# A change to a kernel

A Trainium2 kernel in raw Bass. Each change is traced through the code before it is run; then its result is given, and at the end why.

## The inputs

From the reference program:

~~~python
D_MODEL = 2048
BATCH = 1
SEQ = 256
DEPTH = 2
DEC_BATCH = 8
DEC_SEQ = 1
PAST_LEN = 2048
PAGE_SIZE = 128
N_EVEN = (DEPTH + 1) // 2
N_ODD = DEPTH // 2
EPS = 1e-6
NEG_INF = -1e30
A_HEADS = 16
A_KV_HEADS = 4
A_GROUP = A_HEADS // A_KV_HEADS
HEAD_DIM = 64
A_WIDTH = A_HEADS * HEAD_DIM
A_KV_WIDTH = A_KV_HEADS * HEAD_DIM
WINDOW = 128
SWA_BLOCK = 128
ROPE_THETA = 10000.0
CONV_DIM = D_MODEL // 2
CONV_W = 3
GLA_HEADS = 4
GLA_WIDTH = D_MODEL // 2
GLA_DV = GLA_WIDTH // GLA_HEADS
GLA_DK = GLA_DV // 2
GLA_K_WIDTH = GLA_HEADS * GLA_DK
GLA_RANK = 16
GLA_TAU = 16.0
GLA_CHUNK = 64
POOL_DIM = D_MODEL // 2
POOL_WINDOWS = (2, 4, 8, 16)
POOL_GROUPS = 4
POOL_GDIM = POOL_DIM // POOL_GROUPS
POOL_BUF = 15
D_FF = -(-8 * D_MODEL // (3 * 256)) * 256
EVEN_IN = A_WIDTH + 2 * A_KV_WIDTH + 3 * CONV_DIM
EVEN_OUT = A_WIDTH + CONV_DIM
ODD_IN = 2 * GLA_K_WIDTH + 2 * GLA_WIDTH + GLA_RANK + POOL_DIM
ODD_OUT = GLA_WIDTH + POOL_DIM
~~~

The reference program's inputs, by name, type and shape:

~~~text
x_prompt: float32 [1, 256, 2048]
x_sample: float32 [8, 1, 2048]
cache_swa_k: float32 [1, 8, 128, 4, 64]
cache_swa_v: float32 [1, 8, 128, 4, 64]
state_conv: float32 [1, 8, 2, 1024]
state_gla: float32 [1, 8, 4, 128, 256]
state_pool: float32 [1, 8, 15, 1024]
norm_mix: float32 [2, 2048]
norm_ffn: float32 [2, 2048]
w_in_even: float32 [1, 2048, 4608]
w_out_even: float32 [1, 2048, 2048]
q_norm: float32 [1, 64]
k_norm: float32 [1, 64]
attn_sinks: float32 [1, 16]
conv_w: float32 [1, 3, 1024]
w_in_odd: float32 [1, 2048, 4112]
w_out_odd: float32 [1, 2048, 2048]
w_alpha_up: float32 [1, 16, 512]
b_alpha: float32 [1, 512]
gla_out_norm: float32 [1, 256]
w_pool: float32 [1, 4, 256, 256]
pool_scale: float32 [1, 1024]
w_gate: float32 [2, 2048, 5632]
w_up: float32 [2, 2048, 5632]
w_down: float32 [2, 5632, 2048]
~~~

## The kernel

This version passes the check below. Parts that the changes do not touch are left out, as marked.

~~~python
from contextlib import ExitStack
import numpy as np
import concourse.bass as bass
from concourse import mybir
F32 = mybir.dt.float32
F32R = mybir.dt.float32r
BF16 = mybir.dt.bfloat16
I32 = mybir.dt.int32
ALU = mybir.AluOpType
ACT = mybir.ActivationFunctionType
AX = mybir.AxisListType.X
P = 128
D = 2048
TP, NB = 256, 8
T = TP + NB
KC = D // P
FF = 5632
FC = FF // P
HD, NH, NKV, GRP = 64, 16, 4, 4
PAST = 2048
EPS = 1e-6
GH, GDK, GDV = 4, 128, 256
# ... lines 23 to 27 left out
RING = 4
AHEAD = 3
IN_UNITS = KC // 2
EVEN_GROUPS = 9
ATT = 31
U_EVEN = 0
U_OUT_E = U_EVEN + EVEN_GROUPS * IN_UNITS
U_FFN0 = U_OUT_E + 4 * IN_UNITS
GU_ITERS = FF // COLS
DN_UNITS = FC // 2
U_DN0 = U_FFN0 + GU_ITERS * 2 * IN_UNITS
U_ODD = U_DN0 + 4 * DN_UNITS
U_OUT_O = U_ODD + 8 * IN_UNITS + 2
# ... lines 41 to 43 left out
G_EVEN = 0
G_OUT_E = G_EVEN + EVEN_GROUPS
G_FFN0 = G_OUT_E + 4
G_DN0 = G_FFN0 + 2 * GU_ITERS
G_ODD = G_DN0 + 4
G_OUT_O = G_ODD + 9
G_FFN1 = G_OUT_O + 4
G_DN1 = G_FFN1 + 2 * GU_ITERS
V_MIX, V_FFN, V_CONV, V_PSC, V_BAL, V_GLA, V_Q, V_K = 0, 32, 64, 88, 96, 100, 102, 103
# ... lines 53 to 68 left out
    half = HD // 2
# ... lines 70 to 92 left out
def decoder_step(nc, a, o):
# ... lines 94 to 97 left out
    with ctx:
# ... lines 99 to 101 left out
        def put(name, shape, at, dt=F32):
            size = 1
            for s in shape[1:]:
                size *= s
            size *= 2 if dt == BF16 else 4
            used[name] = (at, at + size)
            return nc.alloc_sbuf_tensor_at(name, shape, dt, offset=at)
        def after(name):
            return (used[name][1] + 31) // 32 * 32
# ... lines 111 to 116 left out
        hh = put("hh", [P, FC, T], after("wlo"), F32R)
        hl = put("hl", [P, FC, T], after("hh"), F32R)
        sqs = put("sqs", [P, 2, 4, T], after("hl"))
        acc4, sq4 = sqs[:, 0, :, :], sqs[:, 1, :, :]
        gbuf = put("gbuf", [P, 4, T], after("sqs"))
        ubuf = put("ubuf", [P, 4, T], after("gbuf"))
        rstd = put("rstd", [P, T], after("ubuf"))
        seed = put("seed", [P, T], after("rstd"))
        ones = put("ones", [P, P], after("seed"))
        cst = put("cst", [P, C_ALL], after("ones"))
        vec = put("vec", [P, NVEC], after("cst"))
        maskb = put("maskb", [P, 2 * P], after("vec"), BF16)
# ... lines 129 to 135 stand in the diff
        rot = cst[:, C_ROT:C_ROT + P]
        ya, yb = used["hh"][0], used["hl"][0]
        reg_a, end_a = ya + KC * T * 4, used["hh"][1]
        reg_b, end_b = yb + KC * T * 4, used["hl"][1]
# ... lines 140 to 161 left out
        yh, yl = hh, hl
        vtok = put("vtok", [P, 2, 1024], ya)
        oF = put("oF", [P, 8, T], yb)
# ... lines 165 to 173 left out
        zr = put("zr", [16, T], after("attS"))
# ... lines 175 to 187 left out
        ps = ctx.enter_context(nc.psum_tensor("ps", [P, 8, 512], F32))
        psf = ps[:, :, :].rearrange("p b n -> p (b n)")
        raw_full = [sem(f"raw_full{s}") for s in range(RING)]
        raw_up = [sem(f"raw_up{s}") for s in range(RING)]
        hi_done = sem("hi_done")
        lo_done = sem("lo_done")
        units_done = sem("units_done")
        tile_done = sem("tile_done")
        evac_t = sem("evac_t")
        evac_g = sem("evac_g")
# ... lines 198 to 201 left out
        sq_done = sem("sq_done")
        acc_sum = sem("acc_sum")
        acc_done = sem("acc_done")
        ss_done = sem("ss_done")
        std_done = sem("std_done")
# ... lines 207 to 210 left out
        hid_done = sem("hid_done")
# ... lines 212 to 219 left out
        ms_done = sem("ms_done")
# ... lines 221 to 286 left out
        sg_silu = sem("sg_silu")
        oc_ok = sem("oc_ok")
        och = sem("och")
# ... lines 290 to 304 left out
        small_ok = sem("small_ok")
        evac_y = sem("evac_y")
        d_y = [sem("d_y0"), sem("d_y1")]
        def at_turn(eng, i, step, first):
            if i is None:
                return first
            return i * step + first if isinstance(i, int) else eng.snap(i * step + first)
# ... lines 312 to 319 left out
        def split_hi(act, n, i=None, step=0, up=None):
# ... lines 321 to 326 left out
            act.wait_ge(raw_full[n % RING], landed)
            if up is not None:
                act.wait_ge(raw_up[n % RING], up)
            if n >= RING:
                act.wait_ge(units_done, free)
# ... lines 332 to 334 left out
        def split_lo(dve, n, i=None, step=0):
            if beyond(n, i, step):
                return
            dve.wait_ge(hi_done, at_turn(dve, i, step, n + 1))
            for dst, src, hi in zip(pieces(wlo, n, True), pieces(raw, n), pieces(whi, n, True)):
                ins = dve.tensor_tensor(dst, src, hi.bitcast(F32), ALU.subtract)
            ins.then_inc(lo_done, 1)
        block = ctx.enter_context(nc.Block())
        @block.sync
        def _(sp):
# ... lines 345 to 389 left out
            for base in ODD_COLS:
                if base is None:
                    for j in range(2):
                        sp.wait_ge(lo_done, n - RING + 1)
                        sp.dma_start(raw[:, n % RING, :].rearrange("p (k n) -> p k n", k=8),
                                     w_odd[8 * P * j:8 * P * (j + 1), ZR:ZR + P].rearrange("(k p) n -> p k n", p=P)
                                     ).then_inc(raw_full[n % RING], 16)
# ... lines 397 to 414 left out
        def _(pe):
            def unit(n, yhi, ylo, k0, bank, first, last, i=None, step=0, taken=None, single=False):
                pe.wait_ge(lo_done, at_turn(pe, i, step, n + 1))
                s = n % RING
                for t in range(4):
                    if taken is not None and t < 3:
                        pe.wait_ge(evac_t, taken[0] + t)
                    if taken is not None and t == 3:
                        pe.wait_ge(evac_g, taken[1])
                    for kk in range(2):
                        c = kk * COLS + t * P
                        for m, (w, r) in enumerate(((whi, yhi), (whi, ylo), (wlo, yhi))):
                            mm = pe.matmul(ps[:, bank + t, 0:T], w[:, s, c:c + P], r[:, k0 + kk, :],
                                           start=first and kk == 0 and m == 0, stop=last and kk == 1 and m == 2)
                    if single and last and t < 3:
                        mm.then_inc(tile_done, 1)
                mm.then_inc(units_done, 1)
            def norm_sum(m):
                if m == 0:
                    pe.wait_ge(acc_done, 3)
                    chunks = 4
                else:
                    pe.wait_ge(acc_sum, m)
# ... lines 438 to 457 left out
            def kv_T():
                pe.wait_ge(qk_ready, 3)
                pe.wait_ge(evac_g, G_EVEN + 3)
# ... lines 461 to 528 left out
            for u in range(EVEN_GROUPS * IN_UNITS):
# ... lines 530 to 534 left out
                unit(U_EVEN + u, xh, xl, 2 * j, 0, j == 0, j == IN_UNITS - 1, single=True,
                     taken=(3 * g - 2, G_EVEN + g) if g and j == 0 else None)
# ... lines 537 to 545 left out
                i, at = divmod(u - ATT, 4)
# ... lines 547 to 560 left out
            def out_proj(U, G, order, tiles, even):
                with pe.Fori(0, 2, 1) as i:
                    for h in range(2):
                        for j in range(IN_UNITS):
                            if j == 0:
                                pe.wait_ge(evac_g, at_turn(pe, i, 2, G - 1) if h == 0 else at_turn(pe, i, 2, G))
                            if h == 1 and j == 0 and not even:
                                pe.wait_ge(ostd, 1)
                            if even and h == 0 and j in (0, 2):
                                pe.wait_ge(conv_l, 1 + j // 2)
                            if even and h == 0 and j == 3:
                                pe.wait_ge(o_done, 9)
                            if not even and h == 0 and j in (0, 2):
                                pe.wait_ge(pml, 4 + 2 * j)
                            if not even and h == 0 and j in (4, 6):
                                pe.wait_ge(ocl, j // 2 - 1)
                            taken = None
                            if h == 0 and j == 0:
                                taken = (tiles - 2, at_turn(pe, i, 1, G))
                            unit(U + IN_UNITS * h + j, yh, yl, 2 * order[j], 4 * h, j == 0, j == IN_UNITS - 1,
                                 i=i, step=2 * IN_UNITS, taken=taken)
            def ffn(layer, U, G, m):
                def gate_up(i, peeled):
                    for h in range(2):
                        for j in range(IN_UNITS):
                            if j == 0:
                                pe.wait_ge(evac_g, at_turn(pe, i, 2, G - 1 + h))
                            if peeled and h == 0:
                                pe.wait_ge(xl_done, 4 * m + j // 2 + 1)
                            if peeled and h == 1 and j == 0:
                                pe.wait_ge(rstd_done, m + 1)
                            unit(U + IN_UNITS * h + j, xh, xl, 2 * j, 4 * h, j == 0, j == IN_UNITS - 1,
                                 i=i, step=2 * IN_UNITS)
                            if peeled and h == 0 and j == 5:
                                pe.wait_ge(evac_g, G)
                                norm_sum(m)
                gate_up(None, True)
                with pe.Fori(1, GU_ITERS, 1) as i:
# ... lines 599 to 615 stand in the diff
                pe.wait_ge(evac_g, G_ODD + 2)
                pe.wait_ge(d_odd, 16)
                for h in range(GH):
                    mm = pe.matmul(ps[:, 4 + h, 0:T], wup[:, h * P:(h + 1) * P], zr[:, :], start=True, stop=True)
# ... lines 620 to 638 left out
            def v_T(half):
                pe.wait_ge(evac_g, G_ODD + 4 + half)
# ... lines 641 to 660 left out
            def gla_out(h):
# ... lines 662 to 667 left out
                for e in range(2):
                    for n in range(NCH):
                        r, q = CH * (n % 2), n // 2
                        out = ps[:, 4 if n % 2 == 0 else 7, e * P + q * CH:e * P + (q + 1) * CH]
                        c0 = h * GDV + e * P
# ... lines 673 to 713 left out
            def out_sum():
# ... lines 715 to 717 left out
                for h in range(GH):
                    for e in range(2):
                        q = 2 * (h % 2) + e
                        mm = pe.matmul(ps[:, 4 + h, 0:T], ones[:, :], (sq4 if h < 2 else acc4)[:, q, :], start=e == 0, stop=e == 1)
                mm.then_inc(oss, 1)
            tiles_before = 3 * EVEN_GROUPS
            for q, (col, s0) in enumerate(zip(ODD_COLS, ODD_FIRST)):
                G = G_ODD + q
                units = IN_UNITS if col is not None else 2
                for j in range(units):
                    s = s0 + j
# ... lines 729 to 739 stand in the diff
                        if q == 0:
# ... lines 741 to 750 stand in the diff
                    if s == 10:
                        pe.wait_ge(std_done, 3)
                        gate_rank()
                    if s == 20:
# ... lines 755 to 780 left out
        def _(act):
            steps = [0]
            def own(ins):
                steps[0] += 1
                ins.then_inc(ac, 1)
                act.wait_ge(ac, steps[0])
# ... lines 787 to 789 left out
            def norm_prep(m, g, G, base, i=None):
                taken = at_turn(act, i, 2, G + 1)
                added = 3 * m + max(g - 1, 0) if i is None else at_turn(act, i, 1 + g, 3 * m)
                c0 = 4 * g
                if m:
                    act.wait_ge(evac_g, taken)
                else:
                    act.wait_ge(d_x[g], 16)
                if i is not None or g > 1:
                    act.wait_ge(acc_done, added)
                c = c0 if i is None else act.snap(i * 8 + c0)
                for t in range(2 if m == g == 0 else 0, 4):
                    ins = act.activation(xh[:, c0 + t, :] if i is None else xh[:, bass.ds(c + t, 1), :],
                                         x[:, c0 + t, :] if i is None else x[:, bass.ds(c + t, 1), :], ACT.Copy,
                                         scale=vec[:, base + c0 + t:base + c0 + t + 1] if i is None
                                         else vec[:, bass.ds(c + base + t, 1)])
                ins.then_inc(xh_done, 1)
                slot = slice(min(g, 1), min(g, 1) + 1) if i is None or g else bass.ds(i, 1)
                act.activation(sqs[:, slot, :, :].rearrange("p o c t -> p (o c t)"),
                               (x[:, c0:c0 + 4, :] if i is None else x[:, bass.ds(c, 4), :]).rearrange("p c t -> p (c t)"),
                               ACT.Square).then_inc(sq_done, 1)
            def inverse_root(r, v, sums, count):
                own(act.activation(r, sums, ACT.Ln, scale=1.0 / count, bias=eps[:, :]))
                act.activation(r, r, ACT.Exp, scale=-0.5)
                return act.activation(v, sums, ACT.Identity, scale=1.0 / count, bias=eps[:, :])
# ... lines 815 to 820 stand in the diff
                ins = act.activation(xh[:, t, :], x[:, t, :], ACT.Copy, scale=vec[:, V_MIX + t:V_MIX + t + 1])
            ins.then_inc(xh_first, 1)
            split_hi(act, 0)
            norm_prep(0, 0, 0, V_MIX)
            split_hi(act, 1)
            split_hi(act, 2)
            norm_prep(0, 1, 1, V_MIX)
# ... lines 828 to 831 left out
            def exps(i):
# ... lines 833 to 841 left out
                act.activation(small[:, b + 16:b + 20], small[:, b + 8:b + 12], ACT.Exp).then_inc(exp_done, 1)
            def take_pT(i):
# ... lines 844 to 847 left out
                act.activation(pT[:, 0:nkb, :], ps[:, 6:6 + nkb, :], ACT.Copy).then_inc(pT_ok, 1)
            def out_hi(i):
                q, kv, p, r, nk = item(i)
                act.wait_ge(pv_done, i + 1)
                act.activation(yh[r:r + HD, 4 * p:4 * p + 4, q * P:(q + 1) * P],
                               ps[r:r + HD, 6, :].rearrange("p (g t) -> p g t", g=4), ACT.Copy).then_inc(oh_done, 1)
# ... lines 854 to 856 left out
            for u in range(EVEN_GROUPS * IN_UNITS):
# ... lines 858 to 863 left out
                if u == 5:
                    act.wait_ge(ms_done, 2)
                    root(0)
                if u == 14:
                    act.wait_ge(d_cst, 16)
                    act.activation(maskb[:, :], cst[:, C_MASK:C_MASK + 2 * P], ACT.Copy).then_inc(maskb_ok, 1)
                    act.activation(identb[:, :], ident, ACT.Copy).then_inc(maskb_ok, 1)
# ... lines 871 to 876 left out
                if u in (10, 11, 12, 13):
                    r, p = divmod(u - 10, 2)
                    src = a["attn_sinks"][0, 8 * p + 4 * r:8 * p + 4 * r + 4].unsqueeze(1).unsqueeze(2)
                    at = HD * r + 32 * p
                    act.dma_start(sink_col[at:at + 32, :], src.broadcast_to([4, NB, 1])).then_inc(d_sink, 16)
# ... lines 882 to 885 left out
                for q, (c0, nq) in enumerate(((0, 4), (4, 4), (8, 2))):
                    if u == IN_UNITS * q + 7:
                        act.wait_ge(evac_g, G_EVEN + q + 1)
                        if q:
                            act.wait_ge(qnorm, q)
                        act.activation(sq4[:, 0:nq, :], qk[:, c0:c0 + nq, :], ACT.Square).then_inc(qsq, 1)
                    if u == IN_UNITS * q + 9:
                        act.wait_ge(qss, q + 1)
                        inverse_root(ubuf[:, 0:nq, :], sq4[:, 0:nq, :], ps[:, 4:4 + nq, 0:T], HD).then_inc(qstd, 1)
                if u == 30:
                    act.wait_ge(kv_ps, 1)
                    act.activation(vT[:, :, :].rearrange("p q c -> p (q c)"), ps[:, 4, :], ACT.Copy).then_inc(kv_tok, 1)
                if u == 33:
                    act.wait_ge(qk_ready, 3)
                    act.wait_ge(evac_g, G_EVEN + 3)
                    act.dma_start(o_kv[:, 0, :, :], qk[:, 8:10, P:T]).then_inc(d_out, 16)
                    act.dma_start(o_kv[:, 1, :, :], vF[:, :, P:T]).then_inc(d_out, 16)
                for h in range(2):
                    if u == (48, 71)[h]:
                        act.wait_ge(conv_y, h + 1)
                        act.activation(yh[:, 8 + 4 * h:12 + 4 * h, :], gbuf[:, :, :], ACT.Copy).then_inc(conv_h, 1)
                i, at = divmod(u - ATT, 4)
# ... lines 908 to 915 left out
                if u == 64:
                    act.wait_ge(sS_done, 1)
                    act.activation(sT[:, :], ps[:, 4, 0:P], ACT.Copy).then_inc(sT_ok, 1)
                if u == 65:
# ... lines 920 to 922 left out
                    act.activation(small[:, 52:53], small[:, 50:51], ACT.Exp).then_inc(eS_done, 1)
                if u == 67:
                    act.wait_ge(pTS_ps, 1)
                    act.activation(pTS[:, :], ps[:, 6, 0:192], ACT.Copy).then_inc(pTS_ok, 1)
                if u == 69:
                    act.wait_ge(oS_ok, 1)
                    act.activation(yh[:, 0:8, TP:T], prod[:, :].rearrange("p (c b) -> p c b", c=8), ACT.Copy).then_inc(oh_done, 1)
                if u == 70:
                    conv_rows(1)
            def out_proj(U, G, m, base, split_rows):
                with act.Fori(0, 2, 1) as i:
                    for h in range(2):
                        for j in range(IN_UNITS):
                            n = U + IN_UNITS * h + j + AHEAD
                            up = (16 * (h + 1), 32) if split_rows and (j + AHEAD) in ATTN_UNITS else None
                            split_hi(act, n, i=i, step=2 * IN_UNITS, up=up)
                        norm_prep(m, h, G + h, base, i=i)
            def ffn(layer, U, G, m):
                def gate_up(i, peeled):
                    for k in range(2 * IN_UNITS):
# ... lines 943 to 945 left out
                        if k == IN_UNITS - 1:
                            act.wait_ge(evac_g, at_turn(act, i, 2, G + 1))
                            act.activation(gbuf[:, :, :], gbuf[:, :, :], ACT.Silu).then_inc(silu_done, 1)
                    act.wait_ge(h_ready, at_turn(act, i, 1, 11 * layer + 1))
                    dst = hh[:, 0:4, :] if i is None else hh[:, bass.ds(act.snap(i * 4), 4), :]
                    act.activation(dst, ubuf[:, :, :], ACT.Copy).then_inc(hh_done, 1)
# ... lines 952 to 954 left out
                U2, G2 = U + 2 * IN_UNITS * GU_ITERS, G + 2 * GU_ITERS
# ... lines 956 to 962 left out
                for k in range(4 * DN_UNITS):
                    split_hi(act, U2 + k + AHEAD)
                    q, at = divmod(k, DN_UNITS)
                    if q and at == 2:
                        act.wait_ge(evac_g, G2 + q)
# ... lines 968 to 973 left out
            act.wait_ge(evac_g, G_ODD)
            act.wait_ge(units_done, U_ODD)
# ... lines 976 to 994 left out
            def pool_rows(half):
                hs = slice(4 * half, 4 * half + 4)
                act.wait_ge(evac_g, G_ODD + 6 + half)
                act.dma_start(o_pp[:, hs, :], ext[:, :, TP:TP + PB]).then_inc(d_pt[0], 16)
                act.dma_start(o_ps[:, hs, :], pst[:, hs, :]).then_inc(d_pt[1], 16)
            for s in range(U_OUT_O - U_ODD):
# ... lines 1001 to 1006 left out
                if s == 12:
                    own(act.activation(sq4[:, :, :], sq4[:, :, :], ACT.Exp, scale=-1.0))
                    act.activation(sq4[:, :, :], sq4[:, :, :], ACT.Ln, bias=ones[:, 0:1]).then_inc(ln_ok, 1)
                if s == 15:
                    act.wait_ge(b_ok, 1)
                    act.activation(acc4[:, :, :], gbuf[:, :, :], ACT.Exp, scale=1.0 / 16)
                    act.activation(sq4[:, :, :], gbuf[:, :, :], ACT.Exp, scale=-1.0 / 16).then_inc(eb_ok, 1)
# ... lines 1014 to 1053 left out
                for half in range(2):
                    if s == 42 + 8 * half:
                        pool_rows(half)
                    if 44 + 8 * half <= s < 48 + 8 * half:
                        c = 4 * half + s - 44 - 8 * half
# ... lines 1059 to 1070 stand in the diff
                if s == 57:
# ... lines 1072 to 1077 stand in the diff
            out_proj(U_OUT_O, G_OUT_O, 3, V_FFN + KC, False)
            act.wait_ge(d_go[0], 32)
            act.wait_ge(d_go[1], 32)
            act.wait_ge(d_gso[0], 64)
            act.wait_ge(d_gso[1], 64)
# ... lines 1083 to 1098 left out
        def _(dve):
            steps = [0]
            def own(ins):
                steps[0] += 1
                ins.then_inc(dv, 1)
                dve.wait_ge(dv, steps[0])
            def norm_rest(r, c0, base, i=None):
                dve.wait_ge(xh_done, at_turn(dve, i, 2, r + 1))
                if r == 0:
                    dve.wait_ge(d_x[0], 16)
                c = c0 if i is None else dve.snap(i * 8 + c0)
                for t in range(2 if r == 0 else 0, 4):
                    at = slice(c0 + t, c0 + t + 1) if i is None else bass.ds(c + t, 1)
# ... lines 1112 to 1117 stand in the diff
                return dve.scalar_tensor_tensor(out, scratch, 1.5, r, ALU.add, ALU.mult)
            def norm_factor(m):
                dve.wait_ge(std_done, m + 1)
                refine(seed[:, :], acc4[:, 0, :], acc4[:, 1, :], rstd[:, :]).then_inc(rstd_done, 1)
                dve.wait_ge(rstd_done, m + 1)
            def take(G, dst, scale, tiles=4, done=None):
                for t in range(tiles):
                    if t == 3:
                        dve.wait_ge(units_done, done)
                    else:
                        dve.wait_ge(tile_done, take.tiles + t + 1)
                    ins = dve.tensor_tensor(dst(t), ps[:, t, 0:T], scale, ALU.mult)
                    ins.then_inc(evac_g if t == tiles - 1 else evac_t, 1)
# ... lines 1131 to 1134 left out
            for t in range(2):
                ins = dve.scalar_tensor_tensor(xl[:, t, :], x[:, t, :], vec[:, V_MIX + t:V_MIX + t + 1], xh[:, t, :].bitcast(F32),
# ... lines 1137 to 1146 left out
            def row_max(i):
# ... lines 1148 to 1153 left out
                dve.tensor_tensor(small[:, b + 8:b + 12], small[:, b + 4:b + 8], sink_row[:, 4 * kv:4 * kv + 4],
                                  ALU.add).then_inc(negm_done, 1)
            def normalise(i):
# ... lines 1157 to 1161 left out
                dve.tensor_tensor(prob[:, i % 2, :, 0:nk], prob[:, i % 2, :, 0:nk],
                                  small[:, b + 20:b + 24].unsqueeze(2).broadcast_to([P, GRP, nk]), ALU.mult).then_inc(pn_done, 1)
            def out_lo(i):
                q, kv, p, r, nk = item(i)
                dve.wait_ge(oh_done, i + 1)
                at = (slice(r, r + HD), slice(4 * p, 4 * p + 4), slice(q * P, (q + 1) * P))
                dve.tensor_tensor(yl[at], ps[r:r + HD, 6, :].rearrange("p (g t) -> p g t", g=4), yh[at].bitcast(F32),
                                  ALU.subtract).then_inc(o_done, 1)
            def conv(h, j):
                for t in range(4):
                    w = vec[:, V_CONV + 8 * j + 4 * h + t:V_CONV + 8 * j + 4 * h + t + 1]
                    for dst, src in ((gbuf[:, t, 0:TP], conv_in[:, t, j:j + TP]),
                                     (gbuf[:, t, TP:T], conv_in[:, t, 258 + NB * j:266 + NB * j])):
                        if j == 0:
                            ins = dve.tensor_scalar(dst, src, w, None, ALU.mult)
                        else:
                            ins = dve.scalar_tensor_tensor(dst, src, w, dst, ALU.mult, ALU.add)
                own(ins)
            for u in range(EVEN_GROUPS * IN_UNITS):
                done = U_EVEN + u + 1
# ... lines 1182 to 1187 stand in the diff
                    norm_rest(2, 8, V_MIX)
                if u == 2:
                    norm_rest(3, 12, V_MIX)
                if u == 16:
# ... lines 1192 to 1199 left out
                if j == IN_UNITS - 1:
                    if g < 3:
                        take(G_EVEN + g, lambda t: qk[:, 4 * g + t, :] if 4 * g + t < 10 else vF[:, t - 2, :], rstd[:, :], done=done)
                    else:
# ... lines 1204 to 1206 left out
                        elif part == 1:
                            take(G_EVEN + g, lambda t: ubuf[:, t, :], rstd[:, :], done=done)
                            dve.wait_ge(evac_g, G_EVEN + g + 1)
# ... lines 1210 to 1216 left out
                        else:
                            take(G_EVEN + g, lambda t: ubuf[:, t, :], rstd[:, :], done=done)
                if j == IN_UNITS - 1:
                    split_lo(dve, U_EVEN + u + AHEAD)
                for h in range(2):
                    if u == (48, 71)[h]:
                        dve.wait_ge(evac_g, G_EVEN + 6 + 3 * h)
                        dve.tensor_tensor(gbuf[:, :, :], ubuf[:, :, :], gbuf[:, :, :], ALU.mult).then_inc(conv_y, 1)
                    if u == (50, 71)[h]:
# ... lines 1226 to 1234 stand in the diff
                    if u == IN_UNITS * q + 10:
                        dve.wait_ge(qstd, q + 1)
                        own(refine(ubuf[:, 0:n, :], sq4[:, 0:n, :], gbuf[:, 0:n, :], ubuf[:, 0:n, :]))
                        dve.scalar_tensor_tensor(qk[:, cs, :], qk[:, cs, :], gain, ubuf[:, 0:n, :], ALU.mult, ALU.mult).then_inc(qnorm, 1)
                    if u == IN_UNITS * q + 13:
# ... lines 1240 to 1242 left out
                        dve.tensor_tensor(gbuf[:, 0:n, :], ps[:, 4:4 + n, 0:T], sin, ALU.mult)
                        own(dve.tensor_tensor(qk[:, cs, :], qk[:, cs, :], cos, ALU.mult))
                        dve.tensor_tensor(qk[:, cs, :], qk[:, cs, :], gbuf[:, 0:n, :], ALU.add).then_inc(qk_ready, 1)
                        dve.wait_ge(qk_ready, q + 1)
                i, at = divmod(u - ATT, 4)
# ... lines 1248 to 1259 left out
                if u == 63:
                    for p in range(2):
                        k = qk[:, 8 + p, TP:T].unsqueeze(1).broadcast_to([P, 4, NB])
                        ins = dve.tensor_tensor(prod[:, 32 * p:32 * p + 32].rearrange("p (c b) -> p c b", c=4),
                                                qk[:, 4 * p:4 * p + 4, TP:T], k, ALU.mult)
                    ins.then_inc(prod_ok, 1)
                if u == 65:
                    dve.wait_ge(sR_done, 1)
                    own(dve.reduce_max(small[:, 48:49], ps[:, 5, 0:P + 1], AX))
                    own(dve.scalar_tensor_tensor(small[:, 49:50], small[:, 48:49], -HD ** -0.5, nsink_col[:, :], ALU.mult, ALU.min))
                    dve.tensor_tensor(small[:, 50:51], small[:, 49:50], sink_col[:, :], ALU.add).then_inc(nS_done, 1)
                if u == 66:
                    dve.wait_ge(eS_done, 1)
                    own(dve.tensor_tensor(small[:, 51:52], small[:, 51:52], small[:, 52:53], ALU.add))
# ... lines 1274 to 1279 stand in the diff
                    for p in range(2):
                        v = vF[:, p, TP:T].unsqueeze(1).broadcast_to([P, 4, NB])
                        ins = dve.tensor_tensor(prod[:, 32 * p:32 * p + 32].rearrange("p (c b) -> p c b", c=4),
                                                pTS[:, P + 32 * p:P + 32 * p + 32].rearrange("p (c b) -> p c b", c=4), v, ALU.mult)
                    own(ins)
                    for r in range(2):
# ... lines 1286 to 1288 left out
                        ins = dve.tensor_tensor(sums, mine, sums, ALU.add)
                    ins.then_inc(oS_ok, 1)
                if u == 69:
                    dve.wait_ge(oh_done, 9)
# ... lines 1293 to 1318 stand in the diff
                            dve.wait_ge(units_done, at_turn(dve, i, 2 * IN_UNITS, U + IN_UNITS))
                            dve.tensor_tensor(gbuf[:, :, :], ps[:, 0:4, 0:T], scale, ALU.mult).then_inc(evac_g, 1)
                    dve.wait_ge(units_done, at_turn(dve, i, 2 * IN_UNITS, U + 2 * IN_UNITS))
                    dve.tensor_tensor(ubuf[:, :, :], ps[:, 4:8, 0:T], scale, ALU.mult).then_inc(evac_g, 1)
                    evac_g_then = at_turn(dve, i, 2, G + 2)
                    silu_done_then = at_turn(dve, i, 1, it + 1)
                    dve.wait_ge(evac_g, evac_g_then)
                    dve.wait_ge(silu_done, silu_done_then)
                    dve.tensor_tensor(ubuf[:, :, :], ubuf[:, :, :], gbuf[:, :, :], ALU.mult).then_inc(h_ready, 1)
                    at = slice(0, 4) if i is None else bass.ds(dve.snap(i * 4), 4)
                    dve.wait_ge(hh_done, at_turn(dve, i, 1, it + 1))
                    dve.tensor_tensor(hl[:, at, :], ubuf[:, :, :], hh[:, at, :].bitcast(F32), ALU.subtract).then_inc(hid_done, 1)
                gate_up(None, True)
# ... lines 1332 to 1345 stand in the diff
                        split_lo(dve, U2 + DN_UNITS * q + j + AHEAD)
                    h = q % 2
                    stage = (gbuf, ubuf)[h]
                    if q > 1:
                        dve.wait_ge(d_y[h], 16)
                    if q < 3:
                        dve.wait_ge(units_done, U2 + DN_UNITS * (q + 1))
                        dve.tensor_tensor(stage[:, :, :], ps[:, 4 * h:4 * h + 4, 0:T], x[:, 4 * q:4 * q + 4, :],
                                          ALU.add).then_inc(evac_g, 1)
# ... lines 1355 to 1365 stand in the diff
            def gla_states(h):
                dve.wait_ge(dl_ps, h + 1)
                if h >= 2:
                    dve.wait_ge(go_ps, h - 1)
                    dve.wait_ge(d_go[h % 2], 16)
                own(dve.tensor_copy(st[:, h % 2, 0, :], ps[:, 5, 0:GDV]))
                for n in range(1, NCH):
                    ins = dve.scalar_tensor_tensor(st[:, h % 2, n, :], st[:, h % 2, n - 1, :],
                                                   acc4[:, h, CH * n + CH - 1:CH * n + CH],
# ... lines 1375 to 1378 left out
            def dec_state(q):
# ... lines 1380 to 1382 left out
                for k in range(2):
                    h = 2 * hp + k
                    ins = dve.scalar_tensor_tensor(sgl[:, q % 4, k, :], sgl[:, q % 4, k, :], acc4[:, h, TP + b:TP + b + 1],
                                                   ps[:, 5 + q % 2, k * GDV:(k + 1) * GDV], ALU.mult, ALU.add)
                ins.then_inc(sg_ok, 1)
            def window_means(g):
# ... lines 1389 to 1399 left out
                own(dve.reduce_sum(small[:, 0:16].rearrange("p (c b) -> p c b", c=2),
                                   pst[:, 2 * g:2 * g + 2, :].rearrange("p c (b j) -> p c b j", b=NB)[:, :, :, 16 - w:16], AX))
                dve.tensor_tensor(dmix[:, :, 0:16], dmix[:, :, 0:16], u[:, :, 0:16], ALU.subtract)
                dve.scalar_tensor_tensor(dmix[:, :, TP:T], small[:, 0:16].rearrange("p (c b) -> p c b", c=2), 1.0 / w, new,
                                         ALU.mult, ALU.subtract).then_inc(dmix_ok, 1)
            for s in range(U_OUT_O - U_ODD):
                done = U_ODD + s + 1
# ... lines 1407 to 1419 stand in the diff
                    if q == 4:
                        dve.wait_ge(vt_ps, 1)
                    take(G_ODD + q, lambda t: vf[:, t, :], rstd[:, :], done=done)
                if q in (5, 6):
# ... lines 1424 to 1427 left out
                    for t in range(4):
                        if t == 3:
                            dve.wait_ge(units_done, done)
                        else:
                            dve.wait_ge(tile_done, take.tiles + t + 1)
                        dve.tensor_tensor(ext[:, t, PB:PB + TP], ps[:, t, 0:TP], rstd[:, 0:TP], ALU.mult)
                        dve.tensor_tensor(pst[:, 4 * (q - 5) + t, PB::16], ps[:, t, TP:T], rstd[:, TP:T], ALU.mult
                                          ).then_inc(evac_g if t == 3 else evac_t, 1)
# ... lines 1436 to 1452 left out
                if s == 14:
                    dve.wait_ge(d0_ok, 3)
                    flat = [z[:, :, :].rearrange("p h t -> p (h t)") for z in (gbuf, d0, acc4)]
                    dve.tensor_tensor_scan(flat[0], flat[1], flat[2], 0.0, ALU.mult, ALU.add).then_inc(b_ok, 1)
                if s == 17:
                    scale = GDK ** -0.5
                    dve.wait_ge(eb_ok, 1)
                    dve.wait_ge(evac_g, G_ODD + 3)
# ... lines 1461 to 1463 left out
                    dve.tensor_tensor(sq4[:, :, :], kg[:, :, :], sq4[:, :, :], ALU.mult).then_inc(kd_ok, 1)
# ... lines 1465 to 1498 left out
                for half in range(2):
                    if s == 42 + 8 * half:
                        window_means(2 * half)
                    if 44 + 8 * half <= s < 48 + 8 * half:
                        c = 4 * half + s - 44 - 8 * half
                        dve.wait_ge(pmh, c + 1)
                        dve.scalar_tensor_tensor(yl[:, 8 + c, :], ps[:, 4, 0:T], vec[:, V_PSC + c:V_PSC + c + 1],
                                                 yh[:, 8 + c, :].bitcast(F32), ALU.mult, ALU.subtract).then_inc(pml, 1)
                    if s == 45 + 8 * half:
                        window_means(2 * half + 1)
                    if s == 60 + 2 * half:
                        for t in range(4):
                            c = 4 * half + t
                            ins = dve.scalar_tensor_tensor(oF[:, c, :], oF[:, c, :], vec[:, V_GLA + c % 2:V_GLA + c % 2 + 1],
                                                           vf[:, c // 2, :], ALU.mult, ALU.mult)
                        own(ins)
                    hs = slice(4 * half, 4 * half + 4)
# ... lines 1516 to 1526 stand in the diff
            steps = [0]
            def own(ins):
# ... lines 1529 to 1552 stand in the diff
            pool.wait_ge(ms_done, 2)
            pool.memset(d0[:, :, 0:TP:CH], 0.0).then_inc(d0_ok, 2)
            pool.memset(d0[:, :, TP:T], 0.0).then_inc(d0_ok, 1)
            def window_sums(g):
                w, cp = WIN[g], 2 * (g % 2)
                pool.wait_ge(evac_g, G_ODD + 6 + g // 2)
# ... lines 1559 to 1564 left out
                while k < w:
                    n -= k
                    dst = tree[:, lvl, :, 0:n]
                    ins = pool.tensor_tensor(dst, src[:, :, 0:n], src[:, :, k:k + n], ALU.add)
                    k *= 2
                    if k < w:
                        own(ins)
                    src, lvl = dst, 1 - lvl
# ... lines 1573 to 1579 stand in the diff
        "w_gate", "w_up", "w_down"]
_SENT = ["cache_swa_k", "cache_swa_v", "state_gla", "w_in_even", "w_out_even", "attn_sinks", "w_in_odd", "w_out_odd",
         "w_alpha_up", "w_pool", "w_gate", "w_up", "w_down"]
_OUTS = [(P, KC, T), (P, 2, 2, T - P), (NB, P - 1, NKV, HD), (NB, P - 1, NKV, HD), (P, 8, 26), (1, 1, GH, GDK, GDV),
# ... lines 1584 to 1589 left out
def kernel(**inputs):
# ... lines 1591 to 1605 left out
    y, kv, k_old, v_old, conv, gp, gs, pp, pst = (r.results[0][f"out_{i}"] for i in range(len(_OUTS)))
# ... lines 1607 to 1610 left out
    conv = unchunked(conv)
# ... lines 1612 to 1614 left out
~~~

## The check

Each version is built for the chip and then run in the instruction-level simulator with its race detector on. The run must end, and the outputs must be finite and agree with the reference within bounds. A version can fail by a data race, a semaphore race, a deadlock, NaN or inf, wrong values, a read of memory that it has not written, or a refusal by the build. The simulator fills memory that was never written with NaN and refuses most reads of bytes that still belong to an earlier tile.

## Change 1, to the kernel above

~~~diff
--- before.py
+++ after.py
@@ -129,7 +129,8 @@
         identb = put("identb", [P, P], after("maskb"), BF16)
         eps = put("eps", [P, 1], after("identb"))
         small = put("small", [P, 64], after("eps"))
-        spare = after("small")
+        small_a = put("small_a", [P, 1], after("small"))
+        spare = after("small_a")
         assert spare <= 229344
         ident = cst[:, C_ID:C_ID + P]
         blk = cst[:, C_BLK:C_BLK + P]
@@ -599,17 +600,16 @@
                     gate_up(i, False)
                 U2, G2 = U + 2 * IN_UNITS * GU_ITERS, G + 2 * GU_ITERS
                 hid = GU_ITERS * (layer + 1)
-                with pe.Fori(0, 2, 1) as i:
-                    for h in range(2):
-                        for j in range(DN_UNITS):
-                            if j == 0:
-                                pe.wait_ge(evac_g, at_turn(pe, i, 2, G2 - 1 + h))
-                            if h == 0 and j == 0:
-                                pe.wait_ge(hid_done, hid - 1)
-                            if h == 0 and j == 20:
-                                pe.wait_ge(hid_done, hid)
-                            unit(U2 + DN_UNITS * h + j, hh, hl, 2 * j, 4 * h, j == 0, j == DN_UNITS - 1,
-                                 i=i, step=2 * DN_UNITS, single=layer == 1 and h == 1)
+                for q in range(4):
+                    for j in range(DN_UNITS):
+                        if j == 0:
+                            pe.wait_ge(evac_g, G2 - 1 + q)
+                        if q == 0 and j == 0:
+                            pe.wait_ge(hid_done, hid - 1)
+                        if q == 0 and j == 20:
+                            pe.wait_ge(hid_done, hid)
+                        unit(U2 + DN_UNITS * q + j, hh, hl, 2 * j, 4 * (q % 2), j == 0, j == DN_UNITS - 1,
+                             single=layer == 1 and q == 3)
             out_proj(U_OUT_E, G_OUT_E, OUT_E_ORDER, 3 * EVEN_GROUPS, True)
             ffn(0, U_FFN0, G_FFN0, 1)
             def gate_rank():
@@ -729,11 +729,9 @@
                     n = U_ODD + s
                     if col is None:
                         pe.wait_ge(lo_done, n + 1)
-                        if j == 0:
-                            pe.wait_ge(evac_t, tiles_before - 2)
                         for k in range(8):
                             for m, (w, r) in enumerate(((whi, xh), (whi, xl), (wlo, xh))):
-                                mm = pe.matmul(ps[0:80, 0, 0:T], w[:, n % RING, k * P:k * P + 80], r[:, 8 * j + k, :],
+                                mm = pe.matmul(ps[0:80, 4, 0:T], w[:, n % RING, k * P:k * P + 80], r[:, 8 * j + k, :],
                                                start=j == k == m == 0, stop=j == 1 and k == 7 and m == 2)
                         mm.then_inc(units_done, 1)
                     else:
@@ -741,10 +739,8 @@
                             pe.wait_ge(xl_done, 8 + j // 2 + 1)
                         if q == 0 and j == 0:
                             pe.wait_ge(evac_g, G - 1)
-                        if q == 2 and j == 0:
-                            pe.wait_ge(evac_g, G)
                         unit(n, xh, xl, 2 * j, 0, j == 0, j == IN_UNITS - 1, single=True,
-                             taken=(tiles_before - 2, G) if q > 2 and j == 0 else None)
+                             taken=(tiles_before - 2, G if q > 2 else G_ODD + 1) if q > 1 and j == 0 else None)
                     if s == 5:
                         pe.wait_ge(evac_g, G_ODD)
                         norm_sum(2)
@@ -815,6 +811,8 @@
             def root(m):
                 act.wait_ge(ss_done, m + 1)
                 inverse_root(seed[:, :], acc4[:, 0, :], ps[:, 4, 0:T], D).then_inc(std_done, 1)
+            act.wait_ge(ms_done, 1)
+            own(act.activation(small_a[:, :], eps[:, :], ACT.Copy))
             act.wait_ge(d_vec, 16)
             act.wait_ge(d_first, 16)
             for t in range(2):
@@ -1059,12 +1057,6 @@
                         act.wait_ge(pm_ps, c + 1)
                         act.activation(yh[:, 8 + c, :], ps[:, 4, 0:T], ACT.Copy,
                                        scale=vec[:, V_PSC + c:V_PSC + c + 1]).then_inc(pmh, 1)
-                    if s == 57 + 8 * half:
-                        act.wait_ge(evac_g, G_ODD + 8 + half)
-                        act.activation(gbuf[:, :, :], gbuf[:, :, :], ACT.Silu).then_inc(sg_silu, 1)
-                    if s == (62, 65)[half]:
-                        act.wait_ge(oc_ok, half + 1)
-                        act.activation(yh[:, 4 * half:4 * half + 4, :], oF[:, 4 * half:4 * half + 4, :], ACT.Copy).then_inc(och, 1)
                 if s == 56:
                     act.wait_ge(so_ps, 16)
                     own(act.activation(oF[:, :, TP:T], ps[:, 7, 0:64].rearrange("p (c b) -> p c b", c=8), ACT.Copy))
@@ -1072,6 +1064,13 @@
                     act.wait_ge(kd_ok, 1)
                     act.activation(sq4, oF[:, 0:4, :], ACT.Square)
                     act.activation(acc4, oF[:, 4:8, :], ACT.Square).then_inc(osq, 1)
+                if s in (57, 65):
+                    act.wait_ge(evac_g, G_ODD + 8 + (s - 57) // 8)
+                    act.activation(gbuf[:, :, :], gbuf[:, :, :], ACT.Silu).then_inc(sg_silu, 1)
+                for half in range(2):
+                    if s == (62, 65)[half]:
+                        act.wait_ge(oc_ok, half + 1)
+                        act.activation(yh[:, 4 * half:4 * half + 4, :], oF[:, 4 * half:4 * half + 4, :], ACT.Copy).then_inc(och, 1)
                 if s == 58:
                     act.wait_ge(oss, 1)
                     inverse_root(vf[:, :, :], ubuf[:, :, :], ps[:, 4:8, 0:T], GDV).then_inc(ostd, 1)
@@ -1112,6 +1111,15 @@
                     g = vec[:, base + c0 + t:base + c0 + t + 1] if i is None else vec[:, bass.ds(c + base + t, 1)]
                     ins = dve.scalar_tensor_tensor(xl[:, at, :], x[:, at, :], g, xh[:, at, :].bitcast(F32), ALU.mult, ALU.subtract)
                 ins.then_inc(xl_done, 1)
+            def add_squares(m, g):
+                dve.wait_ge(sq_done, 4 * m + g + 1)
+                if g > 1:
+                    dve.wait_ge(acc_done, 3 * m + g - 1)
+                dve.tensor_tensor(acc4, acc4, sq4, ALU.add).then_inc(acc_done, 1)
+                if g == 3 and m:
+                    dve.wait_ge(acc_done, 3 * m + 3)
+                    own(dve.tensor_tensor(acc4[:, 0:2, :], acc4[:, 0:2, :], acc4[:, 2:4, :], ALU.add))
+                    dve.tensor_tensor(acc4[:, 0, :], acc4[:, 0, :], acc4[:, 1, :], ALU.add).then_inc(acc_sum, 1)
             def refine(r, v, scratch, out):
                 own(dve.tensor_tensor(scratch, r, r, ALU.mult))
                 own(dve.scalar_tensor_tensor(scratch, scratch, -0.5, v, ALU.mult, ALU.mult))
@@ -1182,6 +1190,10 @@
                 g, j = divmod(u, IN_UNITS)
                 if j < IN_UNITS - 1:
                     split_lo(dve, U_EVEN + u + AHEAD)
+                if u == 0:
+                    dve.wait_ge(small_ok, 1)
+                if u in (0, 2, 4):
+                    add_squares(0, u // 2 + 1)
                 if u == 5:
                     norm_factor(0)
                 if u == 0:
@@ -1226,9 +1238,6 @@
                         dve.wait_ge(conv_h, h + 1)
                         dve.tensor_tensor(yl[:, 8 + 4 * h:12 + 4 * h, :], gbuf[:, :, :],
                                           yh[:, 8 + 4 * h:12 + 4 * h, :].bitcast(F32), ALU.subtract).then_inc(conv_l, 1)
-                for h, first in enumerate((40, 64)):
-                    if 0 <= u - first < 3:
-                        conv(h, u - first)
                 for q, (c0, n) in enumerate(((0, 4), (4, 4), (8, 2))):
                     cs = slice(c0, c0 + n)
                     gain = vec[:, V_Q:V_Q + 1] if q < 2 else vec[:, V_K:V_K + 1]
@@ -1274,6 +1283,9 @@
                     own(dve.reciprocal(small[:, 53:54], small[:, 51:52]))
                     own(dve.tensor_scalar(pS[:, 0:P + 1], pS[:, 0:P + 1], small[:, 53:54], None, ALU.mult))
                     dve.tensor_scalar(dg[:, :], dg[:, :], pS[:, P:P + 1], None, ALU.mult).then_inc(pS_ok, 1)
+                for h, first in enumerate((40, 64)):
+                    if 0 <= u - first < 3:
+                        conv(h, u - first)
                 if u == 68:
                     dve.wait_ge(pvS, 1)
                     dve.wait_ge(pTS_ok, 1)
@@ -1293,26 +1305,29 @@
                     dve.wait_ge(oS_ok, 1)
                     dve.tensor_tensor(yl[:, 0:8, TP:T], prod[:, :].rearrange("p (c b) -> p c b", c=8),
                                       yh[:, 0:8, TP:T].bitcast(F32), ALU.subtract).then_inc(o_done, 1)
-            def residual(G, U, c0, i):
-                h = (c0 // 4) % 2
-                c = dve.snap(i * 8 + c0)
-                dve.wait_ge(units_done, at_turn(dve, i, residual.step, U + 1))
-                at = bass.ds(c, 4)
-                dve.tensor_tensor(x[:, at, :], ps[:, 4 * h:4 * h + 4, 0:T], x[:, at, :], ALU.add).then_inc(evac_g, 1)
-            def out_proj(U, G, r0, base):
-                residual.step = 2 * IN_UNITS
-                with dve.Fori(0, 2, 1) as i:
-                    for h in range(2):
-                        for j in range(IN_UNITS):
-                            split_lo(dve, U + IN_UNITS * h + j + AHEAD, i=i, step=2 * IN_UNITS)
-                        residual(G + h, U + IN_UNITS * (h + 1) - 1, 4 * h, i)
-                        norm_rest(r0 + h, 4 * h, base, i=i)
+            def residual(done, q):
+                h = q % 2
+                dve.wait_ge(units_done, done)
+                dve.tensor_tensor(x[:, 4 * q:4 * q + 4, :], ps[:, 4 * h:4 * h + 4, 0:T], x[:, 4 * q:4 * q + 4, :],
+                                  ALU.add).then_inc(evac_g, 1)
+            def down(U, units, m, base):
+                for q in range(4):
+                    for j in range(units):
+                        split_lo(dve, U + units * q + j + AHEAD)
+                        if q > 1 and j == 2:
+                            add_squares(m, q - 1)
+                    residual(U + units * (q + 1), q)
+                    norm_rest(4 * m + q, 4 * q, base)
+            def out_proj(U, m, base):
+                down(U, IN_UNITS, m, base)
             def ffn(layer, U, G, m):
                 scale = rstd[:, :].unsqueeze(1).broadcast_to([P, 4, T])
                 it = 11 * layer
                 def gate_up(i, peeled):
                     for k in range(2 * IN_UNITS):
                         split_lo(dve, U + k + AHEAD, i=i, step=2 * IN_UNITS)
+                        if peeled and k == 2:
+                            add_squares(m, 3)
                         if peeled and k == 5:
                             norm_factor(m)
                         if k == IN_UNITS - 1:
@@ -1332,14 +1347,8 @@
                 with dve.Fori(1, GU_ITERS, 1) as i:
                     gate_up(i, False)
                 U2, G2 = U + 2 * IN_UNITS * GU_ITERS, G + 2 * GU_ITERS
-                residual.step = 2 * DN_UNITS
                 if layer == 0:
-                    with dve.Fori(0, 2, 1) as i:
-                        for h in range(2):
-                            for j in range(DN_UNITS):
-                                split_lo(dve, U2 + DN_UNITS * h + j + AHEAD, i=i, step=2 * DN_UNITS)
-                            residual(G2 + h, U2 + DN_UNITS * (h + 1) - 1, 4 * h, i)
-                            norm_rest(8 + h, 4 * h, V_MIX + KC, i=i)
+                    down(U2, DN_UNITS, 2, V_MIX + KC)
                     return
                 for q in range(4):
                     for j in range(DN_UNITS):
@@ -1355,11 +1364,11 @@
                         continue
                     for t in range(4):
                         if t < 3:
-                            dve.wait_ge(tile_done, take.tiles + 3 + t + 1)
+                            dve.wait_ge(tile_done, take.tiles + t + 1)
                         else:
                             dve.wait_ge(units_done, U_END)
                         dve.tensor_tensor(stage[:, t, :], ps[:, 4 + t, 0:T], x[:, 12 + t, :], ALU.add).then_inc(evac_y, 1)
-            out_proj(U_OUT_E, G_OUT_E, 4, V_FFN)
+            out_proj(U_OUT_E, 1, V_FFN)
             ffn(0, U_FFN0, G_FFN0, 1)
             take.tiles = 3 * EVEN_GROUPS
             group_end = {s0 + (IN_UNITS if c is not None else 2) - 1: q for q, (c, s0) in enumerate(zip(ODD_COLS, ODD_FIRST))}
@@ -1407,13 +1416,15 @@
                 q = group_end.get(s)
                 if q is None:
                     split_lo(dve, U_ODD + s + AHEAD)
+                if s == 2:
+                    add_squares(2, 3)
                 if s == 5:
                     norm_factor(2)
                 if q == 0:
                     take(G_ODD, lambda t: qg[:, t, :], rstd[:, :], done=done)
                 if q == 1:
                     dve.wait_ge(units_done, done)
-                    dve.tensor_tensor(zr[:, :], ps[0:16, 0, 0:T], rstd[0:16, :], ALU.mult).then_inc(evac_g, 1)
+                    dve.tensor_tensor(zr[:, :], ps[0:16, 4, 0:T], rstd[0:16, :], ALU.mult).then_inc(evac_g, 1)
                 if q == 2:
                     take(G_ODD + 2, lambda t: kg[:, t, :], rstd[:, :], done=done)
                 if q in (3, 4):
@@ -1516,11 +1527,11 @@
                     if s == (61, 65)[half]:
                         dve.wait_ge(sg_silu, half + 1)
                         dve.tensor_tensor(oF[:, hs, :], oF[:, hs, :], gbuf[:, :, :], ALU.mult).then_inc(oc_ok, 1)
-                    if s == (63, 65)[half]:
+                    if s == 65:
                         dve.wait_ge(och, half + 1)
                         dve.wait_ge(oc_ok, half + 1)
                         dve.tensor_tensor(yl[:, hs, :], oF[:, hs, :], yh[:, hs, :].bitcast(F32), ALU.subtract).then_inc(ocl, 1)
-            out_proj(U_OUT_O, G_OUT_O, 12, V_FFN + KC)
+            out_proj(U_OUT_O, 3, V_FFN + KC)
             ffn(1, U_FFN1, G_FFN1, 3)
         @block.gpsimd
         def _(pool):
@@ -1529,24 +1540,10 @@
                 steps[0] += 1
                 ins.then_inc(pl, 1)
                 pool.wait_ge(pl, steps[0])
-            def add_squares(m):
-                for g in range(1, 4):
-                    pool.wait_ge(sq_done, 4 * m + g + 1)
-                    if g > 1:
-                        pool.wait_ge(acc_done, 3 * m + g - 1)
-                    pool.tensor_tensor(acc4, acc4, sq4, ALU.add).then_inc(acc_done, 1)
-                if m == 0:
-                    return
-                pool.wait_ge(acc_done, 3 * m + 3)
-                own(pool.tensor_tensor(acc4[:, 0:2, :], acc4[:, 0:2, :], acc4[:, 2:4, :], ALU.add))
-                pool.tensor_tensor(acc4[:, 0, :], acc4[:, 0, :], acc4[:, 1, :], ALU.add).then_inc(acc_sum, 1)
             pool.memset(eps[:, :], EPS).then_inc(ms_done, 1)
             pool.memset(ones[:, :], 1.0).then_inc(ms_done, 1)
             pool.wait_ge(ms_done, 2)
             pool.memset(small[:, :], 0.0).then_inc(small_ok, 1)
-            add_squares(0)
-            add_squares(1)
-            add_squares(2)
             pool.wait_ge(evac_g, G_ODD)
             pool.wait_ge(units_done, U_ODD)
             own(pool.memset(d0[:, :, :], 1.0))
@@ -1573,7 +1570,6 @@
                 ins.then_inc(tree_ok, 1)
             for g in range(4):
                 window_sums(g)
-            add_squares(3)
 _INS = ["x_prompt", "x_sample", "cache_swa_k", "cache_swa_v", "state_conv", "state_gla", "state_pool",
         "norm_mix", "norm_ffn", "w_in_even", "w_out_even", "q_norm", "k_norm", "attn_sinks", "conv_w",
         "w_in_odd", "w_out_odd", "w_alpha_up", "b_alpha", "gla_out_norm", "w_pool", "pool_scale",
~~~

### Trace

1. The hunks, in order.
 - `small_a`, [P,1], is put after `small`; `spare` moves.
 - PE down projection: `Fori(0, 2, 1)` becomes `for q in range(4)`, on banks 4*(q%2); `single` holds only for layer 1, q 3.
 - PE odd block: the rank group moves from bank 0 to `ps[0:80, 4, 0:T]` and loses `pe.wait_ge(evac_t, tiles_before - 2)`. Group 2 gains `taken`.
 - ACT: copy eps to `small_a`.
 - ACT: the gate Silu and `och` copies move behind the `osq` squares.
 - DVE: `add_squares` arrives from Pool, called at u 0, 2, 4, at q 2, 3 j 2, at k 2, and at s 2.
 - DVE: `conv` moves later within its step.
 - DVE: `down` replaces the looped residuals; the last output waits `take.tiles + t + 1`.
 - DVE: `zr` is read from bank 4; `ocl` for half 0 moves from s 63 to 65.
 - Pool: `add_squares` and its calls go.

2. `small_a`. Pool's first memset writes eps with `ms_done`, and ACT waits `ms_done` 1. Source and destination are SBUF fp32 and the copy is wrapped in `own`, which counts itself. Rounding after `small` costs 32 bytes. The start offset is left out, so no total can be formed.

3. PE down projection. The old evac waits at (i,h) were G2-1+h+2i: G2-1, G2, G2+1, G2+2. The new `G2 - 1 + q` gives the same four. Units were U2+22h+44i and are now U2+22q: 0, 22, 44, 66. Hidden waits stay at q 0. `single` formerly held for h==1 in both turns, six `tile_done` increments in all, hence the old `+ 3`. It now gives three, all at q 3, and DVE waits `take.tiles + 1..3`. The two sides agree.

4. DVE `down`. `residual(U + units * (q + 1), q)` waits for exactly the finished units, with h = q%2 matching PE. `norm_rest(4 * m + q, ...)` waits `xh_done` 4m+q+1; the old r0 values 4, 8, 12 plus h+2i give the same. ACT's `norm_prep` waits for `evac_g` before `xh_done`, so the x written by the residual has landed before DVE reads it again.

5. Can `add_squares` on DVE lock up against ACT? Take out_proj, m=1. At q 2, j 2, DVE waits `sq_done` 6. ACT raises that in `norm_prep(1, 1)`, after `evac_g` G+2 from DVE's q 1 residual and `acc_done` 3. Both are earlier in DVE's order. ACT's third preparation waits `acc_done` 4, raised at q 2, j 2, before the q 2 residual that it also needs. At q 3, j 2, DVE needs `sq_done` 7, from that preparation. The last, `add_squares(1, 3)` at k 2, needs `sq_done` 8; `norm_prep` g=3 waits `acc_done` 5, from q 3. No cycle. The chain then counts `acc_done` 6 and raises `acc_sum` to 1, before PE's `norm_sum(1)` after unit 5.

6. Layer 0's down projection has m=2 and its third addition at s 2; `norm_sum(2)` waits `acc_sum` 2 at s 5. m=3 ends in ffn(1), with `acc_sum` 3. Consistent. For m=0, `acc_done` 3 comes at u 4, ahead of PE's sum. ACT's placing of `norm_prep(0, 2)` and `(0, 3)` is left out.

7. Odd block, group 2. Group 0's take gives three `evac_t` and one `evac_g`, to G_ODD+1. Group 2's `taken` waits tiles 28, 29, 30 and, for bank 3, `evac_g` G_ODD+1. Bank 0 no longer holds rank data, so this covers banks 0 to 3. `gate_rank` still waits `evac_g` G_ODD+2, DVE's `zr` read, before overwriting bank 4.

8. What else uses bank 4 around the rank group? Group 0 covers s 0..7 and the rank group s 8, 9. After unit s 5, PE runs `norm_sum(2)`; `root(m)` waits `ss_done` and reads `ps[:, 4, 0:T]` twice on ACT, in Ln and Identity, then raises `std_done` to 3. PE goes on with s 6 and 7, which write banks 0..3, and at s 8 starts matmuls into partitions 0..79 of bank 4. Is ACT's last read ordered before them?

9. The only wait printed at s 8 is `pe.wait_ge(lo_done, n + 1)`, value U_ODD+9. `split_lo` of unit n raises `lo_done` to n+1, so U_ODD+9 comes from unit U_ODD+8. DVE issues that at s=5, since `split_lo(dve, U_ODD + s + AHEAD)` with AHEAD 3 gives U_ODD+8, and s 5 is no group end. In the same step `norm_factor(2)`, with its wait on `std_done` 3, stands after the split. So `lo_done` U_ODD+9 says nothing of `std_done` through DVE. U_ODD+10, needed at s 9, would, being issued at s 6; s 8 has already written.

10. Could ACT's `hi_done` close it? Unit U_ODD+8 is split by ACT three ahead, at its step 5. The lines around ACT's odd `root(2)` are left out, so its place relative to that split is not shown. No printed line puts the root first. Units s 6 and 7 wait only `lo_done` U_ODD+7 and U_ODD+8, earlier still.

11. The removed line supplied the order: `evac_t` tiles_before-2 was raised by DVE's take at s 7, after `norm_factor(2)`. The surviving `pe.wait_ge(std_done, 3)` sits at s==10, behind both rank units. The FFN shows the same position guarded: its unit 8 writes banks 4..7 and waits `rstd_done`. The PSUM page of the Trainium skill states that a TensorE write and a ScalarE read in one bank and quadrant at once collide, so semaphores must guard by bank.

12. Remaining moves. The Silu on `gbuf` keeps its `evac_g` waits G_ODD+8 and +9. At s 65 DVE's half 0 waits `och` 1, raised at ACT's s 62; half 1 waits `sg_silu` 2, raised after the take. PE needs `ocl` only at j 4 and 6 of the output projection. The `conv` move only changes order within DVE's step. These hold.

13. Ranking: the one open place is bank 4 at s 8, a PE write against ACT's `root(2)` reads with no printed ordering. Two PE units usually separate them in time, so a detector that sees only overlaps, or a hidden ACT order, could let it through. Otherwise the forecast is a data race on that bank, met before any output is compared.

Verdict before the run: it fails with a data race (chance of passing: 36 in 100).

### Result

The version failed with a data race.

~~~text
PsumBankConflict: PSUM bank conflict (core 0): PE WRITE(ps) and the earlier Activation READ(ps) both use PSUM bank 4, partitions 0-31, and nothing orders them: the earlier instruction is Activation instruction #587 and engine PE is only synchronized with Activation instructions through #584.
Prior Instruction I-14327 : ACT Activation out=[dt.float32@sqs_57_set:[[2112, 128], [1, 264]]] in=[dt.float32@ps_set+2048:[[4096, 128], [1, 264]], dt.float32@eps_67_set:[[1, 128], [1, 1]], 0.00048828125, 0] func=ActivationFunctionType.Identity  update:S[std_done]++1
Current Instruction I-7606 :  PE Matmult wait:S[lo_done]>=377 out=[dt.float32@ps_set+2048:[[4096, 80], [1, 264]]] in=[dt.float32r@xh_50_set:[[4224, 128], [1, 264]], dt.float32r@whi_53_set:[[4096, 128], [1, 80]]] start_tensor_calc=True stop_tensor_calc=False tile_size=(128, 128) tile_position=(0, 0) 
~~~

## Trying a fix

Step 9 found it: Activation #587 is the Identity of `root(2)`, raising `std_done`; the PE Matmult that waits `lo_done` 377 is the rank group's first, and PE is synchronised only through #584. The repair here is to order `std_done` 3 before that group; step 11's wait comes too late.

~~~diff
--- before.py
+++ after.py
@@ -730,4 +730,6 @@
                     if col is None:
                         pe.wait_ge(lo_done, n + 1)
+                        if j == 0:
+                            pe.wait_ge(std_done, 3)
                         for k in range(8):
                             for m, (w, r) in enumerate(((whi, xh), (whi, xl), (wlo, xh))):
~~~

`std_done` reaches 3 on completion of the last bank 4 read in `root(2)`, so all rank matmuls then follow it, and the group can stay in bank 4. The sum that `root(2)` awaits is issued after unit s 5, before the new wait, so no cycle appears unless a left-out ACT line makes one. The later wait at s 10 becomes redundant but harmless. The main risk is a second fault among the many moved lines. Chance of passing: 84 in 100.

The patched version passed the check.

The run confirms that nothing else in the change fails this check; the patched version was not run on a chip. The wait cures the fault: `std_done` 3 is raised by the last printed read of bank 4 in `root(2)`, and the rank group stays in that bank. Given up is any overlap of the rank units with that root. No run tested any hunk alone.

## Why change 1 failed

The deciding rule, that a PSUM bank shared by two engines is guarded by semaphore per bank and quadrant, comes from the Trainium skill's PSUM page, and the checker enforces it. Before the change the rank group wrote bank 0, which the root does not read, and its `evac_t` wait also placed it behind `norm_factor(2)`. Overlap on a chip would raise `PSUM_COLLISION` with wrong reads, and an early write would destroy the sums on partitions 0 to 79; neither was run.

The trace in hindsight. The forecast was right. Steps 8 to 11 decided it, and they hold but for one clause of step 10: units s 6 and 7 do not wait only on `lo_done`, since at q 0 they also wait `xl_done` 12. DVE raises that in layer 0's down projection, before the odd block, so it does not order `root(2)` and the conclusion stands. Recounted, U_ODD is 72+32+176+88 = 368, so the value U_ODD+9 of step 9 is the 377 that the message prints.

Step 10 rested on left-out ACT lines and left open whether `hi_done` could order the root first; the message settles it, since #584 falls short of #587. Step 13's doubt, that a detector that "sees only overlaps" might pass it, is settled too: the checker objects to a missing order. Step 7's tile counts depend on how `tiles_before` is updated, in left-out lines; the passing run of the patched version shows no fault there.

To carry over. When a matmul group is moved to another PSUM bank, or a wait before it is dropped, list the last reads and writes of that bank by the other engines in the quadrants that the group writes, and check that the waits met before the first matmul imply that each has completed; an increment by a third engine counts for this only if it is ordered after a wait that covers that access.
